# A change to a kernel

A Trainium2 kernel in raw Bass. Each change is traced through the code before it is run; then its result is given, and at the end why.

## The inputs

From the reference program:

~~~python
D_MODEL = 2048
BATCH = 1
SEQ = 256
DEPTH = 1
EPS = 1e-6
ROPE_THETA = 500000.0
GLA_HEADS = 4
GLA_DK = 128
GLA_DV = 256
GLA_LOWRANK = 16
GLA_TAU = 16.0
GLA_CHUNK = 64
NSA_HEADS = 16
NSA_GROUPS = 4
NSA_HPG = NSA_HEADS // NSA_GROUPS
NSA_DH = 128
ROPE_DIM = NSA_DH // 4
CMP_BLOCK = 32
CMP_STRIDE = 16
SLC_BLOCK = 64
SLC_TOPN = 16
WINDOW = 512
NSA_QCHUNK = 64
PEER_HEADS = 8
PEER_NKEYS = 128
PEER_EXPERTS = PEER_NKEYS * PEER_NKEYS
PEER_DKEY = 128
PEER_TOPK = 16
PEER_CHUNK = 128
NSA_Q_COLS = NSA_HEADS * NSA_DH
NSA_KV_COLS = NSA_GROUPS * NSA_DH
NSA_GATE_COLS = NSA_HEADS * 3
GLA_QK_COLS = GLA_HEADS * GLA_DK
GLA_V_COLS = GLA_HEADS * GLA_DV
MERGE_COLS = D_MODEL
IN_COLS = NSA_Q_COLS + 6 * NSA_KV_COLS + NSA_GATE_COLS + 2 * GLA_QK_COLS + 2 * GLA_V_COLS + GLA_LOWRANK + 2 * MERGE_COLS
kernel_name = "hybrid_gla_nsa_peer_block"
_drawn_inputs = setup_inputs
def setup_inputs(seed: int = 0) -> dict:
    key = jax.random.key(seed)
    ks = jax.random.split(key, 24)
    f32 = jnp.float32
    L, D = DEPTH, D_MODEL
    def nrm(k, shape, scale):
        return jax.random.normal(k, shape, f32) * scale
    offs = jax.random.randint(ks[1], (BATCH, 1), 0, 1024, dtype=jnp.int32)
    positions = offs + jnp.arange(SEQ, dtype=jnp.int32)[None, :]
    return {
        "x": nrm(ks[0], (BATCH, SEQ, D), 1.0),
        "positions": positions,
        "norm1_g": 1.0 + nrm(ks[2], (L, D), 0.02),
        "w_in": nrm(ks[3], (L, D, IN_COLS), D ** -0.5),
        "gla_w_decay": nrm(ks[4], (L, GLA_LOWRANK, GLA_QK_COLS), GLA_LOWRANK ** -0.5),
        "gla_b_decay": nrm(ks[5], (L, GLA_QK_COLS), 0.1),
        "gla_norm_g": 1.0 + nrm(ks[6], (L, GLA_DV), 0.02),
        "nsa_cmp_pos_k": nrm(ks[7], (L, CMP_BLOCK, NSA_DH), 0.02),
        "nsa_cmp_pos_v": nrm(ks[8], (L, CMP_BLOCK, NSA_DH), 0.02),
        "nsa_cmp_k_w1": nrm(ks[9], (L, CMP_BLOCK * NSA_DH, NSA_DH), (CMP_BLOCK * NSA_DH) ** -0.5),
        "nsa_cmp_k_w2": nrm(ks[10], (L, NSA_DH, NSA_DH), NSA_DH ** -0.5),
        "nsa_cmp_v_w1": nrm(ks[11], (L, CMP_BLOCK * NSA_DH, NSA_DH), (CMP_BLOCK * NSA_DH) ** -0.5),
        "nsa_cmp_v_w2": nrm(ks[12], (L, NSA_DH, NSA_DH), NSA_DH ** -0.5),
        "w_up_gla": nrm(ks[13], (L, GLA_V_COLS, D), GLA_V_COLS ** -0.5),
        "w_up_nsa": nrm(ks[14], (L, NSA_Q_COLS, D), NSA_Q_COLS ** -0.5),
        "w_out": nrm(ks[15], (L, D, D), D ** -0.5),
        "norm2_g": 1.0 + nrm(ks[16], (L, D), 0.02),
        "peer_w_q": nrm(ks[17], (L, D, PEER_HEADS * PEER_DKEY), D ** -0.5),
        "peer_sub_k1": nrm(ks[18], (L, PEER_HEADS, PEER_NKEYS, PEER_DKEY // 2), (PEER_DKEY // 2) ** -0.5),
        "peer_sub_k2": nrm(ks[19], (L, PEER_HEADS, PEER_NKEYS, PEER_DKEY // 2), (PEER_DKEY // 2) ** -0.5),
        "peer_u": nrm(ks[20], (L, PEER_EXPERTS, D), D ** -0.5),
        "peer_v": nrm(ks[21], (L, PEER_EXPERTS, D), PEER_HEADS ** -0.5),
        "final_g": 1.0 + nrm(ks[22], (D,), 0.02),
    }
def setup_inputs(seed=0):
    import zlib
    import numpy as np
    out = dict(_drawn_inputs(seed))
    spreads = {}
    factors = {'gla_norm_g': 3.463,
     'nsa_cmp_pos_k': 64.0,
     'nsa_cmp_pos_v': 18.763,
     'final_g': 8.01,
     'norm2_g': 3.212}
    for name, (base, spread) in spreads.items():
        noise = np.random.default_rng([zlib.crc32(name.encode()), seed]).standard_normal(out[name].shape)
        drawn = base * np.exp(spread * noise) if base else spread * noise
        out[name] = __import__('jax').numpy.asarray(drawn.astype(out[name].dtype))
    for name, factor in factors.items():
        out[name] = (out[name] * factor).astype(out[name].dtype)
    return out
~~~

## The kernel

This version passes the check below. Parts that the changes do not touch are left out, as marked.

~~~python
from contextlib import ExitStack
import concourse.bass as bass
import numpy as np
from concourse import mybir
F32 = mybir.dt.float32
F32R = mybir.dt.float32r
BF16 = mybir.dt.bfloat16
I32 = mybir.dt.int32
U32 = mybir.dt.uint32
ALU = mybir.AluOpType
ACT = mybir.ActivationFunctionType
AX = mybir.AxisListType
ds = bass.ds
P = 128
D = 2048
S = 256
NT = S // P
KC = D // P
NB = 512
CU = 4
UW = CU * NB
EPS = 1e-6
GLA_H, GLA_DK, GLA_DV, GLA_LR, GLA_TAU = 4, 128, 256, 16, 16.0
NSA_G, NSA_HPG, DH = 4, 4, 128
NSA_H = NSA_G * NSA_HPG
W1_SLOTS = 6
ROT = DH // 4
HALF = ROT // 2
ROPE_THETA = 500000.0
CMP_BLOCK, CMP_STRIDE = 32, 16
NCMP = (S - CMP_BLOCK) // CMP_STRIDE + 1
PEER_H, PEER_NK, PEER_DK, TOPK = 8, 128, 128, 16
SCALE = float(DH) ** -0.5
MASKED = -1e30
MASKED_MAX = -1e29
B_KCM, B_VCM, B_GQ, B_GK, B_GV, B_GR, B_KSL, B_VSL, B_KWN, B_VWN, B_NQ, B_GA, B_GB = 0, 1, 2, 3, 4, 6, 8, 9, 10, 11, 12, 16, 20
PROJ_BLOCKS = 24
A_BLOCKS = 8
UPB = KC // CU
UPG = GLA_H * GLA_DV // P // CU
U0 = PROJ_BLOCKS * UPB + 4 * (UPG + UPB) + 4 * UPB + 2 * UPB
V0 = U0 + PEER_NK
UNITS = V0 + PEER_NK
RAW = 2
SPLIT = 4
AHEAD = SPLIT - 1
LEVELS = [64, 32, 16, 8, 4, 2, 1]
NL = len(LEVELS) + 2
FIRST = 1
M_FIRST = 2
KL_POOL = 5
L128, LDIAG = len(LEVELS), len(LEVELS) + 1
ROUTES = NT * PEER_H
PICKS = PEER_H * TOPK
TB = 16
U_IT = PEER_NK // 8
I_T1, I_T2, I_T3 = 4, 8, 14
VB = 4
def hybrid_block(nc, io):
    ctx = ExitStack()
    with ctx:
        def sem(name):
            return ctx.enter_context(nc.semaphore(name))
        def place(stack, name, shape, dt=F32):
            return stack.enter_context(nc.sbuf_tensor(name, shape, dt))
        KB = 1024
        buf = {}
        def region(offset, limit, *specs):
            with ExitStack() as stack:
                if offset:
                    stack.enter_context(nc.sbuf_tensor(f"below_{specs[0][0]}", [P, offset], mybir.dt.uint8))
                size = 0
                for name, shape, *dt in specs:
                    dt = dt[0] if dt else F32
                    buf[name] = stack.enter_context(nc.sbuf_tensor(name, shape, dt))
                    size += -(-int(np.prod(shape[1:])) * (2 if dt == BF16 else 4) // 32) * 32
                assert offset + size <= limit, (specs[0][0], offset + size, limit)
        AT_W, AT_EVAC, AT_MIX, AT_YN, AT_NSA, AT_X, END = (n * KB - 192 for n in (1, 81, 89, 130, 162, 192, 208))
# ... lines 79 to 104 left out
        region(AT_EVAC, AT_MIX, ("keys", [P, PEER_H, 2 * PEER_NK]))
        region(AT_MIX, AT_MIX + 16 * KB, ("sc", [P, ROUTES, 2 * PEER_NK]))
        region(AT_NSA, AT_NSA + 8 * KB, ("qpT", [P, PEER_H, S]))
        region(AT_MIX + 16 * KB, AT_YN, ("hst", [P, 2, 4 * S]), ("hs", [P, 2, 2 * S]), ("rs_row", [P, S]), ("rt", [P, 3, ROUTES, TOPK]),
               ("gate_b", [P, TB, PEER_NK]))
        region(AT_NSA + 16 * KB, AT_X, ("rtT", [P, 3, S]), ("rt16", [P, 3, TB]),
               ("iota", [P, PEER_NK]), ("s_now", [P, 2, PEER_NK]), ("s_cut", [P, 2, PEER_NK]), ("v_top", [P, 2, TOPK]),
               ("i_top", [P, 2, TOPK], U32), ("if_top", [P, 2, TOPK]), ("cand", [P, TOPK, TOPK]), ("cand_cut", [P, TOPK, TOPK]),
               ("vals", [P, TOPK]), ("flat", [P, TOPK], U32), ("ab", [P, 2, TOPK], U32), ("abf", [P, 2, TOPK]),
               ("ones", [P, P]), ("rs_diag", [P, NT, P]), ("hot", [P, 2, TOPK, TOPK]), ("e12", [P, 2, TOPK]), ("rexp", [P, TOPK]), ("rst", [P, 4]))
        region(AT_NSA, AT_NSA + 16 * KB, ("hot1a", [P, TB, PEER_NK]), ("hot2a", [P, TB, PEER_NK]))
        region(AT_MIX, AT_MIX + 16 * KB, ("hot1b", [P, TB, PEER_NK]), ("hot2b", [P, TB, PEER_NK]))
        region(AT_EVAC, AT_MIX, ("gate_a", [P, TB, PEER_NK]))
        region(AT_MIX, AT_MIX + 16 * KB, ("h_in", [P, 2, VB, S]), ("g_tab", [P, S // TB, 2 * VB, TB]))
        region(AT_NSA, AT_NSA + 16 * KB, ("w_up", [P, 2, VB, S], F32R), ("w_low", [P, 2, VB, S], F32R))
        region(AT_YN, AT_NSA, ("out_t", [P, NT, D]))
        region(AT_MIX + 16 * KB, AT_YN, ("gf", [P, D]), ("sq_last", [P, D]))
        ident, rstd1, rstd2, stat, sq_x1, w_raw, w_hi, w_lo, evac = (buf["ident"], buf["rstd1"], buf["rstd2"], buf["stat"], buf["sq_x1"], buf["w_raw"], buf["w_hi"], buf["w_lo"], buf["evac"])
        ygT_hi, ygT_lo, ynT_hi, ynT_lo, x_nat, hT_hi, hT_lo, gates, cos_t = (buf["ygT_hi"], buf["ygT_lo"], buf["ynT_hi"], buf["ynT_lo"], buf["x_nat"], buf["hT_hi"], buf["hT_lo"], buf["gates"], buf["cos_t"])
# ... lines 124 to 127 left out
        kL, att_m, att_T, y_g, gst, qk_n, rot_n, v_n, qkT = (buf["kL"], buf["att_m"], buf["att_T"], buf["y_g"], buf["gst"], buf["qk_n"], buf["rot_n"], buf["v_n"], buf["qkT"])
        g_n, vc_n, sm, smc, mx, nmx, sums, wts, pT = (buf["g_n"], buf["vc_n"], buf["sm"], buf["smc"], buf["mx"], buf["nmx"], buf["sums"], buf["wts"], buf["pT"])
        pcT, mT_hi, mT_lo, g2, gab, qpT, keys, sc, hst = (buf["pcT"], buf["mT_hi"], buf["mT_lo"], buf["g2"], buf["gab"], buf["qpT"], buf["keys"], buf["sc"], buf["hst"])
        hs, rs_row, rt, gate_a, gate_b, rtT, rt16, iota, s_now = (buf["hs"], buf["rs_row"], buf["rt"], buf["gate_a"], buf["gate_b"], buf["rtT"], buf["rt16"], buf["iota"], buf["s_now"])
        s_cut, v_top, i_top, if_top, cand, cand_cut, vals, flat, ab = (buf["s_cut"], buf["v_top"], buf["i_top"], buf["if_top"], buf["cand"], buf["cand_cut"], buf["vals"], buf["flat"], buf["ab"])
        abf, hot, e12, rexp, rst, hot1a, hot2a, hot1b, hot2b, h_in = (buf["abf"], buf["hot"], buf["e12"], buf["rexp"], buf["rst"], buf["hot1a"], buf["hot2a"], buf["hot1b"], buf["hot2b"], buf["h_in"])
        g_tab, w_up, w_low, out_t, gf, sq_last = (buf["g_tab"], buf["w_up"], buf["w_low"], buf["out_t"], buf["gf"], buf["sq_last"])
        hots = ((hot1a, hot2a), (hot1b, hot2b))
        glr, newton, ones, rs_diag = buf["glr"], buf["newton"], buf["ones"], buf["rs_diag"]
        mrg = evac
        h2T = buf["h2T"]
        zT = kvT_c[:, 0, :, :].rearrange("p g t -> p (g t)")
        zA = kvT_c[:, 1, :, :].rearrange("p g t -> p (g t)")
        psum = ctx.enter_context(nc.psum_tensor("psum", [P, 8, NB], F32))
        hid = nc.dram_tensor("hid_scratch", [PEER_NK // 4, P, 4 * S], F32, kind="Internal").ap()
        tab = nc.dram_tensor("tab_scratch", [S // TB, P, PEER_NK, TB], F32, kind="Internal").ap()
        proj = nc.dram_tensor("proj_scratch", [PROJ_BLOCKS, P, NT, NB], F32, kind="Internal").ap()
        def sems(*names):
            return [sem(n) for n in names]
# ... lines 147 to 153 left out
        hi_done, lo_done, unit_done, evac_done = sems("hi_done", "lo_done", "unit_done", "evac_done")
# ... lines 155 to 168 left out
        x1_done, sq2, xg2_done, xt_done, x_hi, x_lo, ms2_done, sq2_done, rs2_done, h2_done = sems(
            "x1_done", "sq2", "xg2_done", "xg2_turned", "x_hi", "x_lo", "ms2_done", "sq2_done", "rs2_done", "h2_done")
        qpt_out, sc_done, sc_out, keys_in, iota_in, gf_in = sems("queryT_out", "sc_done", "sc_out", "keys_in", "iota_in", "gf_in")
        rsd_done, rs_row_done, rs_row_out, r_vals, r_exp, routed = sems(
            "rs_diag_done", "rs_row_done", "rs_row_out", "r_vals", "r_exp", "routed")
        hid_cross, hid_summed, hid_scaled, hid_gelu = sems("hid_cross", "hid_summed", "hid_scaled", "hid_gelu")
        hid_st = sems("hid_stored0", "hid_stored1")
        rt_turned, rt_out, rt16_done, hot1_done, hot2_done, tab_done, tab_out = sems(
            "rt_turned", "rt_out", "rt16_done", "hot1_done", "hot2_done", "tab_done", "tab_out")
        tab_st = sems("tab_stored0", "tab_stored1")
        v_in, prod_done, wup_done, wlow_done, acc_done = sems("v_operands_in", "prod_done", "w_up_done", "w_low_done", "acc_done")
        x2_done, fsq, fms, frs, out_done, out_st = sems("x2_done", "fsq", "fms", "frs", "out_done", "out_stored")
        block = ctx.enter_context(nc.Block())
        def wait_alone(eng, s, value):
            eng.wait_ge(s, value)
            eng.nop(nofuse=True)
# ... lines 185 to 216 left out
        def _(pool):
# ... lines 218 to 295 left out
            def v_load(i):
                pool.dma_start(h_in[:, :, :, :].rearrange("p a c t -> p a (c t)"),
                               hid[ds(i * 2, 2), :, :].rearrange("a p n -> p a n")).then_inc(v_in, 16)
                pool.dma_start(g_tab[:, :, :, :], tab[:, :, ds(i * 2 * VB, 2 * VB), :].rearrange("b p c t -> p b c t")).then_inc(v_in, 16)
            def hidden_scale(m, q):
                wait_alone(pool, hid_summed, m + 1)
                both = hs[:, q, :].rearrange("p (a t) -> p a t", a=2)
                pool.tensor_tensor(both, both, rs_row[:, None, :].to_broadcast([P, 2, S]), ALU.mult).then_inc(hid_scaled, 1)
            pool.wait_ge(rs_row_out, 1)
            with pool.Fori(0, I_T3 + 1) as i:
                for j in range(4):
                    hidden_scale(i * 4 + j, j % 2)
            pool.wait_ge(tab_done, S // TB)
            pool.wait_ge(hid_st[0], 16 * (I_T3 - 1))
            pool.wait_ge(hid_st[1], 16 * (I_T3 - 1))
            pool.wait_ge(tab_st[0], 16 * 10)
            pool.wait_ge(tab_st[1], 16 * 6)
            v_load(0)
            for m in range(4 * (I_T3 + 1), 4 * U_IT):
                hidden_scale(m, m % 2)
            pool.wait_ge(hid_st[0], 16 * U_IT)
            pool.wait_ge(hid_st[1], 16 * U_IT)
            pool.dma_start(gf[:, :], io["gf"].partition_broadcast(P)).then_inc(gf_in, 16)
            with pool.Fori(1, PEER_NK // (2 * VB)) as i:
                wait_alone(pool, wlow_done, i * 2)
                v_load(i)
        @block.scalar
        def _(act):
            for s in (g_sig, g_yhi, o_hi, pt_a, m_hi, x_hi):
                act.sem_inc(s, FIRST)
# ... lines 326 to 517 left out
            def route_exp(u):
                act.wait_ge(r_vals, u + 1)
                act.activation(rexp[:, :], vals[:, :], ACT.Exp, bias=rst[:, 0:1], accum_out=rst[:, 1:2]).then_inc(r_exp, 1)
            def table_out(tb, half, prior):
                act.wait_ge(tab_done, tb + 1)
                if prior is not None:
                    act.wait_ge(tab_st[half], 16 * prior)
                dst = (gate_a, gate_b)[half]
                act.activation(dst[:, :, :].rearrange("p a b -> p (a b)").rearrange("p (c t) -> p t c", t=TB),
                               psum[:, 4:8, :].rearrange("p b (t c) -> p (b t) c", c=PEER_NK), ACT.Copy).then_inc(tab_out, 1)
                act.wait_ge(tab_out, tb + 1)
                dram = tab[tb] if isinstance(tb, int) else tab[ds(tb, 1), :, :, :].rearrange("a p c t -> p (a c) t")
                act.dma_start(dram, dst[:, :, :].rearrange("p a b -> p (a b)").rearrange("p (c t) -> p c t", t=TB)).then_inc(tab_st[half], 16)
            def picks_out(t):
                act.wait_ge(rt_turned, t + 1)
                act.activation(rtT[:, :, t * P:(t + 1) * P], psum[:, 4, 0:3 * P].rearrange("p (w n) -> p w n", w=3), ACT.Copy).then_inc(rt_out, 1)
            def hidden_out(i, j):
                m, half = i * 4 + j, j // 2
                act.wait_ge(hid_scaled, m + 1)
                if j % 2 == 0 and not (isinstance(i, int) and i == 0):
                    act.wait_ge(hid_st[half], i * 16)
                o = (j % 2) * 2 * S
                act.activation(hst[:, half, o:o + 2 * S], hs[:, j % 2, :], ACT.Gelu_apprx_tanh).then_inc(hid_gelu, 1)
                if j % 2 == 1:
                    act.wait_ge(hid_gelu, m + 1)
                    dst = hid[2 * i + half] if isinstance(i, int) else hid[ds(i * 2 + half, 1), :, :].rearrange("a p n -> p (a n)")
                    act.dma_start(dst, hst[:, half, :]).then_inc(hid_st[half], 16)
            def hidden(i, routes=False, tile=None, one=False, two=False):
                for k in range(8):
# ... lines 547 to 551 left out
                    if k % 2 == 1:
                        m, j = i * 4 + k // 2, k // 2
                        act.wait_ge(unit_done, i * 8 + (U0 + k + 1))
                        if not (isinstance(i, int) and m < 2):
                            act.wait_ge(hid_gelu, m - 1)
                        act.activation(hs[:, j % 2, :].rearrange("p (a t) -> p a t", a=2), psum[:, 2 * (j % 2):2 * (j % 2) + 2, S:2 * S], ACT.Copy).then_inc(hid_cross, 1)
                        if j:
                            hidden_out(i, j - 1)
                        elif not (isinstance(i, int) and i == 0):
                            hidden_out(i - 1, 3)
                    if k == 6 and one:
                        first = isinstance(i, int) and i == I_T1
                        table_out(i - I_T1, 0, None if first else i - I_T1)
                    if k % 4 == 3 and two:
                        j, half = i - I_T2, k // 4
                        first = isinstance(i, int) and i == I_T2
                        prior = j + (I_T2 - I_T1) if half == 0 else None if first else j
                        table_out(j * 2 + (I_T2 - I_T1 + half), half, prior)
                    if k == 4 and isinstance(i, int) and i == U_IT - 1:
                        weights_upper(0, 0)
            def weights_upper(m, half):
                act.wait_ge(prod_done, m + 1)
                act.activation(w_up[:, half, :, :], h_in[:, half, :, :], ACT.Copy).then_inc(wup_done, 1)
            hidden(0, routes=True)
            with act.Fori(1, I_T1) as i:
                hidden(i, routes=True)
# ... lines 578 to 586 left out
            def experts_out(i, last=False):
                for k in range(8):
                    if not (last and k + AHEAD >= 8):
                        hi(i * 8 + (V0 + k + AHEAD), k + AHEAD)
                    if k == 0:
                        weights_upper(i * 2 + 1, 1)
                    if k == 4 and not last:
                        weights_upper(i * 2 + 2, 0)
            experts_out(0)
            with act.Fori(1, PEER_NK // 8 - 1) as i:
                experts_out(i)
            experts_out(PEER_NK // 8 - 1, True)
            for t in range(NT):
                act.wait_ge(x2_done, t + 1)
                act.activation(sq_last[:, :], x_nat[:, t, :], ACT.Square, accum_out=stat[:, t:t + 1]).then_inc(fsq, 1)
# ... lines 602 to 604 left out
        def _(pe):
# ... lines 606 to 879 left out
            def hidden(i, tile=None, one=False, two=False):
                for k in range(8):
# ... lines 882 to 887 left out
                    s = k % SPLIT
                    for c in range(KC):
                        uh, ul = w_hi[:, s, c * P:(c + 1) * P], w_lo[:, s, c * P:(c + 1) * P]
                        pe.matmul(psum[:, k % 4, :], uh, h2T[:, c, :, :].rearrange("p a t -> p (a t)"), start=c == 0, stop=False, skip_group_check=True)
                        ins = pe.matmul(psum[:, k % 4, S:2 * S], ul, h2T[:, c, 0, :], start=False, stop=c == KC - 1, skip_group_check=True)
                    ins.then_inc(unit_done, 1)
                    if k == 0 and tile is not None:
                        turn_picks(tile)
                    if k == 5 and one:
                        table(i - I_T1, 0, 0 if isinstance(i, int) and i == I_T1 else i - I_T1)
                    if k % 4 == 2 and two:
                        tb = i * 2 + (k // 4 - I_T2 - I_T1)
                        table(tb, k // 4, tb)
            def turn_picks(t):
                pe.wait_ge(routed, PEER_H * (t + 1))
                if t:
                    pe.wait_ge(tab_out, I_T2 - I_T1)
                for w in range(3):
                    ins = pe.transpose(psum[:, 4, w * P:(w + 1) * P], rt[:, w, t * PEER_H:(t + 1) * PEER_H, :].rearrange("p u k -> p (u k)"), ident[:, :])
                ins.then_inc(rt_turned, 1)
            def table(tb, half, prior):
                pe.wait_ge(hot1_done, tb + 1)
                pe.wait_ge(hot2_done, tb + 1)
                if not (isinstance(prior, int) and prior == 0):
                    pe.wait_ge(tab_out, prior)
                for j in range(TB):
                    ins = pe.matmul(psum[:, 4 + j // 4, (j % 4) * P:(j % 4 + 1) * P], hots[half][0][:, j, :], hots[half][1][:, j, :], start=True, stop=True, skip_group_check=True)
                ins.then_inc(tab_done, 1)
            pe.wait_ge(rs_row_out, 1)
            hidden(0)
# ... lines 918 to 937 left out
            def experts(i, ks=range(8)):
                for k in ks:
# ... lines 940 to 943 left out
                        pe.wait_ge(wlow_done, i * 2 + (k // VB + 1))
                    first = isinstance(i, int) and i == 0 and k == 0
                    if first:
                        pe.wait_ge(tab_out, S // TB)
                    products(k, 1, first)
                    if first:
                        pe.wait_ge(hid_summed, PEER_NK // 2)
# ... lines 951 to 957 left out
            pe.wait_ge(wlow_done, 2 * U_IT)
            for t in range(NT):
                for k in range(VB, 8):
                    ins = products(k, t, last=k == 7)
                ins.then_inc(acc_done, 1)
        @block.vector
        def _(dve):
# ... lines 965 to 1221 left out
            ROUTE = 20
# ... lines 1223 to 1252 left out
                    dve.wait_ge(r_exp, u + 1)
                    step(dve.reciprocal(rst[:, 2:3], rst[:, 1:2]))
                    dve.tensor_scalar(rt[:, 2, ds(u, 1), :].rearrange("p u k -> p (u k)"), rexp[:, :], rst[:, 2:3], None, ALU.mult).then_inc(routed, 1)
            def picks_hot(tb, half, prior, parts=range(5)):
                hot1, hot2 = hots[half]
                for part in parts:
                    if part == 0:
                        if prior is not None:
                            dve.wait_ge(hot2_done, tb)
                            dve.wait_ge(tab_done, prior)
                        dve.tensor_copy(rt16[:, :, :], rtT[:, :, ds(tb * TB, TB)]).then_inc(rt16_done, 1)
                        dve.wait_ge(rt16_done, tb + 1)
                        dve.tensor_tensor(hot1[:, :, :], iota[:, None, :].to_broadcast([P, TB, PEER_NK]),
                                          rt16[:, 0, :, None].to_broadcast([P, TB, PEER_NK]), ALU.is_equal).then_inc(hot1_done, 1)
                    else:
                        for j in range((part - 1) * TB // 4, part * TB // 4):
                            ins = dve.tensor_scalar(hot2[:, j, :], iota[:, :], rt16[:, 1, j:j + 1], rt16[:, 2, j:j + 1], ALU.is_equal, ALU.mult)
                        if part == 4:
                            ins.then_inc(hot2_done, 1)
            def weights(m, half):
                x = h_in[:, half, :, :]
                dve.tensor_tensor(x.rearrange("p c (b t) -> p c b t", t=TB), x.rearrange("p c (b t) -> p c b t", t=TB),
                                  g_tab[:, :, half * VB:(half + 1) * VB, :].rearrange("p b c t -> p c b t"), ALU.mult).then_inc(prod_done, 1)
                dve.wait_ge(wup_done, m + 1)
                dve.tensor_tensor(w_low[:, half, :, :], x, w_up[:, half, :, :].bitcast(F32), ALU.subtract).then_inc(wlow_done, 1)
            def hidden(i, routes=False, one=False, two=False):
                for k in range(8):
                    if routes:
                        route(i * 2 + k // 4, k % 4)
                    if k < 5 and one:
                        first = isinstance(i, int) and i == I_T1
                        if first and k == 0:
                            dve.wait_ge(rt_out, 1)
                        picks_hot(i - I_T1, 0, None if first else i - I_T1, [k])
                    if k % 4 == 0 and two:
                        tb = i * 2 + (k // 4 - I_T2 - I_T1)
                        first = isinstance(i, int) and i == I_T2
                        if first and k == 0:
                            dve.wait_ge(rt_out, 2)
                        picks_hot(tb, k // 4, I_T2 - I_T1 if first else tb - 1)
                    lo(i * 8 + (U0 + k + AHEAD), k + AHEAD)
                    if k % 2 == 1:
                        m = i * 4 + k // 2
                        q = k // 2 % 2
                        dve.wait_ge(hid_cross, m + 1)
                        both = hs[:, q, :].rearrange("p (a t) -> p a t", a=2)
                        dve.tensor_tensor(both, both, psum[:, 2 * q:2 * q + 2, 0:S], ALU.add).then_inc(hid_summed, 1)
                    if k == 4 and isinstance(i, int) and i == U_IT - 1:
                        dve.wait_ge(v_in, 32)
                        weights(0, 0)
# ... lines 1303 to 1320 left out
            def experts_out(i, last=False):
                for k in range(8):
                    if not (last and k + AHEAD >= 8):
                        lo(i * 8 + (V0 + k + AHEAD), k + AHEAD)
                    if k == 0:
                        dve.wait_ge(unit_done, i * 8 + V0)
                        weights(i * 2 + 1, 1)
                    if k == 4 and not last:
                        dve.wait_ge(unit_done, i * 8 + (V0 + 4))
                        dve.wait_ge(v_in, i * 32 + 64)
                        weights(i * 2 + 2, 0)
            experts_out(0)
            with dve.Fori(1, PEER_NK // 8 - 1) as i:
                experts_out(i)
            experts_out(PEER_NK // 8 - 1, True)
            dve.wait_ge(gf_in, 16)
            for t in range(NT):
                dve.wait_ge(acc_done, t + 1)
# ... lines 1339 to 1345 left out
ROUND = float(3 << 22)
TWO_PI = (6.28125, 0.0019350051879882812, float(2 * np.pi - 6.28125 - 0.0019350051879882812))
# ... lines 1348 to 1366 left out
def _layout(a):
# ... lines 1368 to 1377 left out
    keys = np.zeros((P, PEER_H, 2 * PEER_NK), np.float32)
# ... lines 1379 to 1381 left out
    return {
# ... lines 1383 to 1385 left out
        "posT": np.stack([a["nsa_cmp_pos_k"][0], a["nsa_cmp_pos_v"][0]]).transpose(2, 0, 1),
        "w1": w1.transpose(0, 1, 3, 2, 4).reshape(8, DH, CMP_BLOCK // 4, DH),
        "w2": np.stack([a["nsa_cmp_k_w2"][0], a["nsa_cmp_v_w2"][0]], axis=1),
        "gla_g": a["gla_norm_g"], "g2": a["norm2_g"], "gf": a["final_g"][None, :], "keys": keys,
    }
def kernel(**inputs):
    import concourse.bacc as bacc
# ... lines 1393 to 1396 left out
    io = {name: nc.dram_tensor(f"in_{name}", arrays[f"in_{name}"].shape, mybir.dt.from_np(arrays[f"in_{name}"].dtype), kind="ExternalInput").ap()
          for name in laid}
    io["out"] = nc.dram_tensor("out_0", (S, D), F32, kind="ExternalOutput").ap()
# ... lines 1400 to 1403 left out
~~~

## The check

Each version is built for the chip and then run in the instruction-level simulator with its race detector on. The run must end, and the outputs must be finite and agree with the reference within bounds. A version can fail by a data race, a semaphore race, a deadlock, NaN or inf, wrong values, a read of memory that it has not written, or a refusal by the build. The simulator fills memory that was never written with NaN and refuses most reads of bytes that still belong to an earlier tile. The race detector takes semaphore waits and drains, with what follows from them, as order. Queue order serves between TensorE's matmuls and transposes, except in the row-tile case below; on another engine it does not order a compute instruction's write after an earlier compute instruction's read, whatever the distance. It also counts as data races, when nothing orders them, two engines on one PSUM bank and 32-partition quadrant, reads included; two matmuls from different row tiles of one tiling mode into one bank and quadrant; and two Pool instructions in which different Q7 cores both read or both write the same 16 partitions, the cores being counted from each operand's start partition. A wait on an engine's compute instruction covers its earlier compute instructions. Most reads of SBUF or PSUM bytes last written under another tensor's name are refused, padding included.

## Change 1, to the kernel above

~~~diff
--- before.py
+++ after.py
@@ -53,8 +53,14 @@
 ROUTES = NT * PEER_H
 PICKS = PEER_H * TOPK
 TB = 16
+G = 32
+NU = S - G
+TAB0 = G // TB
+NTAB = NU // TB
+RING = 4
+GJ = PICKS * G // P
 U_IT = PEER_NK // 8
-I_T1, I_T2, I_T3 = 4, 8, 14
+I_T1, I_T2, I_T3 = 4, 8, 13
 VB = 4
 def hybrid_block(nc, io):
     ctx = ExitStack()
@@ -105,17 +111,20 @@
         region(AT_EVAC, AT_MIX, ("keys", [P, PEER_H, 2 * PEER_NK]))
         region(AT_MIX, AT_MIX + 16 * KB, ("sc", [P, ROUTES, 2 * PEER_NK]))
         region(AT_NSA, AT_NSA + 8 * KB, ("qpT", [P, PEER_H, S]))
-        region(AT_MIX + 16 * KB, AT_YN, ("hst", [P, 2, 4 * S]), ("hs", [P, 2, 2 * S]), ("rs_row", [P, S]), ("rt", [P, 3, ROUTES, TOPK]),
-               ("gate_b", [P, TB, PEER_NK]))
+        region(AT_MIX + 16 * KB, AT_MIX + 32 * KB, ("hst", [P, 2, 4 * NU]), ("hs", [P, 2, 2 * NU]), ("rs_row", [P, S]), ("rt", [P, 3, ROUTES, TOPK]))
         region(AT_NSA + 16 * KB, AT_X, ("rtT", [P, 3, S]), ("rt16", [P, 3, TB]),
                ("iota", [P, PEER_NK]), ("s_now", [P, 2, PEER_NK]), ("s_cut", [P, 2, PEER_NK]), ("v_top", [P, 2, TOPK]),
                ("i_top", [P, 2, TOPK], U32), ("if_top", [P, 2, TOPK]), ("cand", [P, TOPK, TOPK]), ("cand_cut", [P, TOPK, TOPK]),
                ("vals", [P, TOPK]), ("flat", [P, TOPK], U32), ("ab", [P, 2, TOPK], U32), ("abf", [P, 2, TOPK]),
-               ("ones", [P, P]), ("rs_diag", [P, NT, P]), ("hot", [P, 2, TOPK, TOPK]), ("e12", [P, 2, TOPK]), ("rexp", [P, TOPK]), ("rst", [P, 4]))
+               ("ones", [P, P]), ("rs_diag", [P, NT, P]), ("hot", [P, 2, TOPK, TOPK]), ("e12", [P, 2, TOPK]), ("rexp", [P, TOPK]), ("rst", [P, 4]),
+               ("gsel", [P, 3, GJ]), ("gidx_f", [P, 2, GJ]), ("gidx", [P, 2, GJ], U32), ("dots", [P, GJ]), ("hid_g", [P, GJ]), ("wts_g", [P, GJ]), ("rs_g", [P, 1]))
         region(AT_NSA, AT_NSA + 16 * KB, ("hot1a", [P, TB, PEER_NK]), ("hot2a", [P, TB, PEER_NK]))
-        region(AT_MIX, AT_MIX + 16 * KB, ("hot1b", [P, TB, PEER_NK]), ("hot2b", [P, TB, PEER_NK]))
+        region(AT_EVAC, AT_MIX, ("x_rep", [P, D]))
+        region(AT_EVAC, AT_MIX, ("y_acc", [P, D]))
+        region(AT_YN, AT_NSA, ("ring", [P, RING, D]))
+        region(AT_X - 2 * KB, AT_X, ("sel", [P, P]))
         region(AT_EVAC, AT_MIX, ("gate_a", [P, TB, PEER_NK]))
-        region(AT_MIX, AT_MIX + 16 * KB, ("h_in", [P, 2, VB, S]), ("g_tab", [P, S // TB, 2 * VB, TB]))
+        region(AT_MIX, AT_MIX + 16 * KB, ("h_in", [P, 2, VB, NU]), ("g_tab", [P, NTAB, 2 * VB, TB]))
         region(AT_NSA, AT_NSA + 16 * KB, ("w_up", [P, 2, VB, S], F32R), ("w_low", [P, 2, VB, S], F32R))
         region(AT_YN, AT_NSA, ("out_t", [P, NT, D]))
         region(AT_MIX + 16 * KB, AT_YN, ("gf", [P, D]), ("sq_last", [P, D]))
@@ -128,19 +137,21 @@
         kL, att_m, att_T, y_g, gst, qk_n, rot_n, v_n, qkT = (buf["kL"], buf["att_m"], buf["att_T"], buf["y_g"], buf["gst"], buf["qk_n"], buf["rot_n"], buf["v_n"], buf["qkT"])
         g_n, vc_n, sm, smc, mx, nmx, sums, wts, pT = (buf["g_n"], buf["vc_n"], buf["sm"], buf["smc"], buf["mx"], buf["nmx"], buf["sums"], buf["wts"], buf["pT"])
         pcT, mT_hi, mT_lo, g2, gab, qpT, keys, sc, hst = (buf["pcT"], buf["mT_hi"], buf["mT_lo"], buf["g2"], buf["gab"], buf["qpT"], buf["keys"], buf["sc"], buf["hst"])
-        hs, rs_row, rt, gate_a, gate_b, rtT, rt16, iota, s_now = (buf["hs"], buf["rs_row"], buf["rt"], buf["gate_a"], buf["gate_b"], buf["rtT"], buf["rt16"], buf["iota"], buf["s_now"])
+        hs, rs_row, rt, gate_a, rtT, rt16, iota, s_now = (buf["hs"], buf["rs_row"], buf["rt"], buf["gate_a"], buf["rtT"], buf["rt16"], buf["iota"], buf["s_now"])
         s_cut, v_top, i_top, if_top, cand, cand_cut, vals, flat, ab = (buf["s_cut"], buf["v_top"], buf["i_top"], buf["if_top"], buf["cand"], buf["cand_cut"], buf["vals"], buf["flat"], buf["ab"])
-        abf, hot, e12, rexp, rst, hot1a, hot2a, hot1b, hot2b, h_in = (buf["abf"], buf["hot"], buf["e12"], buf["rexp"], buf["rst"], buf["hot1a"], buf["hot2a"], buf["hot1b"], buf["hot2b"], buf["h_in"])
+        abf, hot, e12, rexp, rst, hot1a, hot2a, h_in = (buf["abf"], buf["hot"], buf["e12"], buf["rexp"], buf["rst"], buf["hot1a"], buf["hot2a"], buf["h_in"])
         g_tab, w_up, w_low, out_t, gf, sq_last = (buf["g_tab"], buf["w_up"], buf["w_low"], buf["out_t"], buf["gf"], buf["sq_last"])
-        hots = ((hot1a, hot2a), (hot1b, hot2b))
+        gsel, gidx_f, gidx, dots, hid_g, wts_g, rs_g = (buf["gsel"], buf["gidx_f"], buf["gidx"], buf["dots"], buf["hid_g"], buf["wts_g"], buf["rs_g"])
+        x_rep, y_acc, ring, sel = buf["x_rep"], buf["y_acc"], buf["ring"], buf["sel"]
+        hg = g2
         glr, newton, ones, rs_diag = buf["glr"], buf["newton"], buf["ones"], buf["rs_diag"]
         mrg = evac
         h2T = buf["h2T"]
         zT = kvT_c[:, 0, :, :].rearrange("p g t -> p (g t)")
         zA = kvT_c[:, 1, :, :].rearrange("p g t -> p (g t)")
         psum = ctx.enter_context(nc.psum_tensor("psum", [P, 8, NB], F32))
-        hid = nc.dram_tensor("hid_scratch", [PEER_NK // 4, P, 4 * S], F32, kind="Internal").ap()
-        tab = nc.dram_tensor("tab_scratch", [S // TB, P, PEER_NK, TB], F32, kind="Internal").ap()
+        hid = nc.dram_tensor("hid_scratch", [PEER_NK // 4, P, 4 * NU], F32, kind="Internal").ap()
+        tab = nc.dram_tensor("tab_scratch", [NTAB, P, PEER_NK, TB], F32, kind="Internal").ap()
         proj = nc.dram_tensor("proj_scratch", [PROJ_BLOCKS, P, NT, NB], F32, kind="Internal").ap()
         def sems(*names):
             return [sem(n) for n in names]
@@ -175,7 +186,11 @@
         hid_st = sems("hid_stored0", "hid_stored1")
         rt_turned, rt_out, rt16_done, hot1_done, hot2_done, tab_done, tab_out = sems(
             "rt_turned", "rt_out", "rt16_done", "hot1_done", "hot2_done", "tab_done", "tab_out")
-        tab_st = sems("tab_stored0", "tab_stored1")
+        tab_st = sem("tab_stored")
+        rep_in, hg_done, gidx_done, dots_done, hidg_done, zero_done, sel_done, y_done = sems(
+            "rep_in", "hg_done", "gidx_done", "dots_done", "hidg_done", "zero_done", "sel_done", "y_done")
+        ring_in = sems(*(f"ring_in{k}" for k in range(RING)))
+        ring_used = sem("ring_used")
         v_in, prod_done, wup_done, wlow_done, acc_done = sems("v_operands_in", "prod_done", "w_up_done", "w_low_done", "acc_done")
         x2_done, fsq, fms, frs, out_done, out_st = sems("x2_done", "fsq", "fms", "frs", "out_done", "out_stored")
         block = ctx.enter_context(nc.Block())
@@ -300,25 +315,44 @@
             def hidden_scale(m, q):
                 wait_alone(pool, hid_summed, m + 1)
                 both = hs[:, q, :].rearrange("p (a t) -> p a t", a=2)
-                pool.tensor_tensor(both, both, rs_row[:, None, :].to_broadcast([P, 2, S]), ALU.mult).then_inc(hid_scaled, 1)
+                pool.tensor_tensor(both, both, rs_row[:, None, G:S].to_broadcast([P, 2, NU]), ALU.mult).then_inc(hid_scaled, 1)
+            def gather(n):
+                j = n % GJ
+                rows = io["u_rows"] if n < GJ else io["w_units"].rearrange("a p n -> (a p) n")
+                if n >= RING:
+                    pool.wait_ge(ring_used, n - RING + 1)
+                pool.indirect_dma_start(ring[:, n % RING, :], None, rows,
+                                        bass.IndirectOffsetOnAxis(ap=gidx[:, n // GJ, j:j + 1], axis=0)).then_inc(ring_in[n % RING], 16)
+            pool.wait_ge(x1_done, 4)
+            pool.wait_ge(sc_done, 2)
+            for g in range(P // G):
+                pool.dma_start(x_rep[g * G:(g + 1) * G, :], x_nat[0:G, 0, :]).then_inc(rep_in, 16)
+            pool.wait_ge(rep_in, 16 * (P // G))
+            pool.wait_ge(xg2_done, 4)
+            pool.tensor_tensor(hg[:, :], g2[:, :], x_rep[:, :], ALU.mult).then_inc(hg_done, 1)
             pool.wait_ge(rs_row_out, 1)
             with pool.Fori(0, I_T3 + 1) as i:
                 for j in range(4):
                     hidden_scale(i * 4 + j, j % 2)
-            pool.wait_ge(tab_done, S // TB)
+            pool.wait_ge(routed, ROUTES)
             pool.wait_ge(hid_st[0], 16 * (I_T3 - 1))
             pool.wait_ge(hid_st[1], 16 * (I_T3 - 1))
-            pool.wait_ge(tab_st[0], 16 * 10)
-            pool.wait_ge(tab_st[1], 16 * 6)
+            pool.wait_ge(tab_st, 16 * NTAB)
             v_load(0)
             for m in range(4 * (I_T3 + 1), 4 * U_IT):
                 hidden_scale(m, m % 2)
             pool.wait_ge(hid_st[0], 16 * U_IT)
             pool.wait_ge(hid_st[1], 16 * U_IT)
             pool.dma_start(gf[:, :], io["gf"].partition_broadcast(P)).then_inc(gf_in, 16)
-            with pool.Fori(1, PEER_NK // (2 * VB)) as i:
-                wait_alone(pool, wlow_done, i * 2)
+            pool.wait_ge(unit_done, V0)
+            pool.wait_ge(gidx_done, 1)
+            for n in range(RING):
+                gather(n)
+            for i in range(1, PEER_NK // (2 * VB)):
+                pool.wait_ge(wlow_done, i * 2)
                 v_load(i)
+                for n in range(4 * i, 4 * i + 4):
+                    gather(n)
         @block.scalar
         def _(act):
             for s in (g_sig, g_yhi, o_hi, pt_a, m_hi, x_hi):
@@ -518,16 +552,18 @@
             def route_exp(u):
                 act.wait_ge(r_vals, u + 1)
                 act.activation(rexp[:, :], vals[:, :], ACT.Exp, bias=rst[:, 0:1], accum_out=rst[:, 1:2]).then_inc(r_exp, 1)
-            def table_out(tb, half, prior):
+            def table_out(tb):
                 act.wait_ge(tab_done, tb + 1)
-                if prior is not None:
-                    act.wait_ge(tab_st[half], 16 * prior)
-                dst = (gate_a, gate_b)[half]
+                if isinstance(tb, int) and tb == 0:
+                    act.wait_ge(hg_done, 1)
+                else:
+                    act.wait_ge(tab_st, tb * 16)
+                dst = gate_a
                 act.activation(dst[:, :, :].rearrange("p a b -> p (a b)").rearrange("p (c t) -> p t c", t=TB),
                                psum[:, 4:8, :].rearrange("p b (t c) -> p (b t) c", c=PEER_NK), ACT.Copy).then_inc(tab_out, 1)
                 act.wait_ge(tab_out, tb + 1)
                 dram = tab[tb] if isinstance(tb, int) else tab[ds(tb, 1), :, :, :].rearrange("a p c t -> p (a c) t")
-                act.dma_start(dram, dst[:, :, :].rearrange("p a b -> p (a b)").rearrange("p (c t) -> p c t", t=TB)).then_inc(tab_st[half], 16)
+                act.dma_start(dram, dst[:, :, :].rearrange("p a b -> p (a b)").rearrange("p (c t) -> p c t", t=TB)).then_inc(tab_st, 16)
             def picks_out(t):
                 act.wait_ge(rt_turned, t + 1)
                 act.activation(rtT[:, :, t * P:(t + 1) * P], psum[:, 4, 0:3 * P].rearrange("p (w n) -> p w n", w=3), ACT.Copy).then_inc(rt_out, 1)
@@ -536,8 +572,8 @@
                 act.wait_ge(hid_scaled, m + 1)
                 if j % 2 == 0 and not (isinstance(i, int) and i == 0):
                     act.wait_ge(hid_st[half], i * 16)
-                o = (j % 2) * 2 * S
-                act.activation(hst[:, half, o:o + 2 * S], hs[:, j % 2, :], ACT.Gelu_apprx_tanh).then_inc(hid_gelu, 1)
+                o = (j % 2) * 2 * NU
+                act.activation(hst[:, half, o:o + 2 * NU], hs[:, j % 2, :], ACT.Gelu_apprx_tanh).then_inc(hid_gelu, 1)
                 if j % 2 == 1:
                     act.wait_ge(hid_gelu, m + 1)
                     dst = hid[2 * i + half] if isinstance(i, int) else hid[ds(i * 2 + half, 1), :, :].rearrange("a p n -> p (a n)")
@@ -554,24 +590,20 @@
                         act.wait_ge(unit_done, i * 8 + (U0 + k + 1))
                         if not (isinstance(i, int) and m < 2):
                             act.wait_ge(hid_gelu, m - 1)
-                        act.activation(hs[:, j % 2, :].rearrange("p (a t) -> p a t", a=2), psum[:, 2 * (j % 2):2 * (j % 2) + 2, S:2 * S], ACT.Copy).then_inc(hid_cross, 1)
+                        act.activation(hs[:, j % 2, :].rearrange("p (a t) -> p a t", a=2), psum[:, 2 * (j % 2):2 * (j % 2) + 2, NU:2 * NU], ACT.Copy).then_inc(hid_cross, 1)
                         if j:
                             hidden_out(i, j - 1)
                         elif not (isinstance(i, int) and i == 0):
                             hidden_out(i - 1, 3)
                     if k == 6 and one:
-                        first = isinstance(i, int) and i == I_T1
-                        table_out(i - I_T1, 0, None if first else i - I_T1)
+                        table_out(i - I_T1)
                     if k % 4 == 3 and two:
-                        j, half = i - I_T2, k // 4
-                        first = isinstance(i, int) and i == I_T2
-                        prior = j + (I_T2 - I_T1) if half == 0 else None if first else j
-                        table_out(j * 2 + (I_T2 - I_T1 + half), half, prior)
+                        table_out(i * 2 + (k // 4 - I_T2 - I_T1))
                     if k == 4 and isinstance(i, int) and i == U_IT - 1:
                         weights_upper(0, 0)
             def weights_upper(m, half):
                 act.wait_ge(prod_done, m + 1)
-                act.activation(w_up[:, half, :, :], h_in[:, half, :, :], ACT.Copy).then_inc(wup_done, 1)
+                act.activation(w_up[:, half, :, G:S], h_in[:, half, :, :], ACT.Copy).then_inc(wup_done, 1)
             hidden(0, routes=True)
             with act.Fori(1, I_T1) as i:
                 hidden(i, routes=True)
@@ -593,9 +625,13 @@
                     if k == 4 and not last:
                         weights_upper(i * 2 + 2, 0)
             experts_out(0)
-            with act.Fori(1, PEER_NK // 8 - 1) as i:
+            with act.Fori(1, U_IT // 2) as i:
                 experts_out(i)
-            experts_out(PEER_NK // 8 - 1, True)
+            act.wait_ge(dots_done, 1)
+            act.activation(hid_g[:, :], dots[:, :], ACT.Gelu_apprx_tanh, scale=rs_g[:, 0:1]).then_inc(hidg_done, 1)
+            with act.Fori(U_IT // 2, U_IT - 1) as i:
+                experts_out(i)
+            experts_out(U_IT - 1, True)
             for t in range(NT):
                 act.wait_ge(x2_done, t + 1)
                 act.activation(sq_last[:, :], x_nat[:, t, :], ACT.Square, accum_out=stat[:, t:t + 1]).then_inc(fsq, 1)
@@ -888,16 +924,15 @@
                     s = k % SPLIT
                     for c in range(KC):
                         uh, ul = w_hi[:, s, c * P:(c + 1) * P], w_lo[:, s, c * P:(c + 1) * P]
-                        pe.matmul(psum[:, k % 4, :], uh, h2T[:, c, :, :].rearrange("p a t -> p (a t)"), start=c == 0, stop=False, skip_group_check=True)
-                        ins = pe.matmul(psum[:, k % 4, S:2 * S], ul, h2T[:, c, 0, :], start=False, stop=c == KC - 1, skip_group_check=True)
+                        pe.matmul(psum[:, k % 4, 0:2 * NU].rearrange("p (a t) -> p a t", a=2), uh, h2T[:, c, :, G:S], start=c == 0, stop=False, skip_group_check=True)
+                        ins = pe.matmul(psum[:, k % 4, NU:2 * NU], ul, h2T[:, c, 0, G:S], start=False, stop=c == KC - 1, skip_group_check=True)
                     ins.then_inc(unit_done, 1)
                     if k == 0 and tile is not None:
                         turn_picks(tile)
                     if k == 5 and one:
-                        table(i - I_T1, 0, 0 if isinstance(i, int) and i == I_T1 else i - I_T1)
+                        table(i - I_T1)
                     if k % 4 == 2 and two:
-                        tb = i * 2 + (k // 4 - I_T2 - I_T1)
-                        table(tb, k // 4, tb)
+                        table(i * 2 + (k // 4 - I_T2 - I_T1))
             def turn_picks(t):
                 pe.wait_ge(routed, PEER_H * (t + 1))
                 if t:
@@ -905,13 +940,13 @@
                 for w in range(3):
                     ins = pe.transpose(psum[:, 4, w * P:(w + 1) * P], rt[:, w, t * PEER_H:(t + 1) * PEER_H, :].rearrange("p u k -> p (u k)"), ident[:, :])
                 ins.then_inc(rt_turned, 1)
-            def table(tb, half, prior):
+            def table(tb):
                 pe.wait_ge(hot1_done, tb + 1)
                 pe.wait_ge(hot2_done, tb + 1)
-                if not (isinstance(prior, int) and prior == 0):
-                    pe.wait_ge(tab_out, prior)
+                if not (isinstance(tb, int) and tb == 0):
+                    pe.wait_ge(tab_out, tb)
                 for j in range(TB):
-                    ins = pe.matmul(psum[:, 4 + j // 4, (j % 4) * P:(j % 4 + 1) * P], hots[half][0][:, j, :], hots[half][1][:, j, :], start=True, stop=True, skip_group_check=True)
+                    ins = pe.matmul(psum[:, 4 + j // 4, (j % 4) * P:(j % 4 + 1) * P], hot1a[:, j, :], hot2a[:, j, :], start=True, stop=True, skip_group_check=True)
                 ins.then_inc(tab_done, 1)
             pe.wait_ge(rs_row_out, 1)
             hidden(0)
@@ -944,7 +979,8 @@
                         pe.wait_ge(wlow_done, i * 2 + (k // VB + 1))
                     first = isinstance(i, int) and i == 0 and k == 0
                     if first:
-                        pe.wait_ge(tab_out, S // TB)
+                        pe.wait_ge(tab_out, NTAB)
+                        pe.wait_ge(zero_done, 2)
                     products(k, 1, first)
                     if first:
                         pe.wait_ge(hid_summed, PEER_NK // 2)
@@ -958,7 +994,12 @@
             pe.wait_ge(wlow_done, 2 * U_IT)
             for t in range(NT):
                 for k in range(VB, 8):
-                    ins = products(k, t, last=k == 7)
+                    ins = products(k, t, last=t == 1 and k == 7)
+                if t == 0:
+                    pe.wait_ge(y_done, 1)
+                    pe.wait_ge(sel_done, 2)
+                    for q in range(4):
+                        ins = pe.matmul(psum[:, q, :], sel[:, :], y_acc[:, q * NB:(q + 1) * NB], start=False, stop=True, skip_group_check=True)
                 ins.then_inc(acc_done, 1)
         @block.vector
         def _(dve):
@@ -1253,14 +1294,14 @@
                     dve.wait_ge(r_exp, u + 1)
                     step(dve.reciprocal(rst[:, 2:3], rst[:, 1:2]))
                     dve.tensor_scalar(rt[:, 2, ds(u, 1), :].rearrange("p u k -> p (u k)"), rexp[:, :], rst[:, 2:3], None, ALU.mult).then_inc(routed, 1)
-            def picks_hot(tb, half, prior, parts=range(5)):
-                hot1, hot2 = hots[half]
+            def picks_hot(tb, parts=range(5)):
+                hot1, hot2 = hot1a, hot2a
                 for part in parts:
                     if part == 0:
-                        if prior is not None:
+                        if not (isinstance(tb, int) and tb == 0):
                             dve.wait_ge(hot2_done, tb)
-                            dve.wait_ge(tab_done, prior)
-                        dve.tensor_copy(rt16[:, :, :], rtT[:, :, ds(tb * TB, TB)]).then_inc(rt16_done, 1)
+                            dve.wait_ge(tab_done, tb)
+                        dve.tensor_copy(rt16[:, :, :], rtT[:, :, ds(tb * TB + G, TB)]).then_inc(rt16_done, 1)
                         dve.wait_ge(rt16_done, tb + 1)
                         dve.tensor_tensor(hot1[:, :, :], iota[:, None, :].to_broadcast([P, TB, PEER_NK]),
                                           rt16[:, 0, :, None].to_broadcast([P, TB, PEER_NK]), ALU.is_equal).then_inc(hot1_done, 1)
@@ -1269,12 +1310,52 @@
                             ins = dve.tensor_scalar(hot2[:, j, :], iota[:, :], rt16[:, 1, j:j + 1], rt16[:, 2, j:j + 1], ALU.is_equal, ALU.mult)
                         if part == 4:
                             ins.then_inc(hot2_done, 1)
+            def gather_rows():
+                dve.wait_ge(routed, ROUTES)
+                for g in range(P // G):
+                    p = slice(g * G, (g + 1) * G)
+                    dve.tensor_copy(gsel[p, :, :], rt[0:G, :, 2 * g:2 * g + 2, :].rearrange("p w u k -> p w (u k)"))
+                    ins = dve.tensor_copy(rs_g[p, :], rstd2[0:G, 0:1])
+                step(ins)
+                dve.scalar_tensor_tensor(gidx_f[:, 0, :], gsel[:, 0, :], float(PEER_NK), gsel[:, 1, :], ALU.mult, ALU.add)
+                step(dve.scalar_tensor_tensor(gidx_f[:, 1, :], gsel[:, 1, :], float(PEER_NK), gsel[:, 0, :], ALU.mult, ALU.add))
+                step(dve.tensor_scalar(gidx_f[:, 1, :], gidx_f[:, 1, :], float(V0 * P), None, ALU.add))
+                dve.tensor_copy(gidx[:, :, :], gidx_f[:, :, :]).then_inc(gidx_done, 1)
+                dve.wait_ge(tab_done, NTAB)
+                dve.memset(w_up[:, :, :, 0:G].bitcast(F32), 0.0).then_inc(zero_done, 1)
+                dve.memset(w_low[:, :, :, 0:G].bitcast(F32), 0.0).then_inc(zero_done, 1)
+                dve.memset(sel[:, :], 0.0).then_inc(sel_done, 1)
+                dve.wait_ge(sel_done, 1)
+                dve.tensor_reduce(sel[:, 0:G], ident[:, :].rearrange("p (g c) -> p c g", c=G), AX.X, ALU.add).then_inc(sel_done, 1)
+            def gathered(n):
+                j, slot = n % GJ, n % RING
+                dve.wait_ge(ring_in[slot], 16 * (n // RING + 1))
+                if n == 0:
+                    dve.wait_ge(hg_done, 1)
+                if n == GJ:
+                    dve.wait_ge(hidg_done, 1)
+                    step(dve.tensor_tensor(wts_g[:, :], hid_g[:, :], gsel[:, 2, :], ALU.mult))
+                    dve.wait_ge(tab_st, 16 * NTAB)
+                if n < GJ:
+                    ins = dve.tensor_tensor_reduce(ring[:, slot, :], ring[:, slot, :], hg[:, :], 1.0, 0.0, ALU.mult, ALU.add, dots[:, j:j + 1])
+                    ins.then_inc(ring_used, 1)
+                    if j == GJ - 1:
+                        dve.wait_ge(ring_used, GJ)
+                        dve.sem_inc(dots_done, 1)
+                elif j == 0:
+                    dve.tensor_scalar(y_acc[:, :], ring[:, slot, :], wts_g[:, 0:1], None, ALU.mult).then_inc(ring_used, 1)
+                else:
+                    dve.wait_ge(ring_used, n)
+                    dve.scalar_tensor_tensor(y_acc[:, :], ring[:, slot, :], wts_g[:, j:j + 1], y_acc[:, :], ALU.mult, ALU.add).then_inc(ring_used, 1)
+                    if j == GJ - 1:
+                        dve.wait_ge(ring_used, 2 * GJ)
+                        dve.sem_inc(y_done, 1)
             def weights(m, half):
                 x = h_in[:, half, :, :]
                 dve.tensor_tensor(x.rearrange("p c (b t) -> p c b t", t=TB), x.rearrange("p c (b t) -> p c b t", t=TB),
                                   g_tab[:, :, half * VB:(half + 1) * VB, :].rearrange("p b c t -> p c b t"), ALU.mult).then_inc(prod_done, 1)
                 dve.wait_ge(wup_done, m + 1)
-                dve.tensor_tensor(w_low[:, half, :, :], x, w_up[:, half, :, :].bitcast(F32), ALU.subtract).then_inc(wlow_done, 1)
+                dve.tensor_tensor(w_low[:, half, :, G:S], x, w_up[:, half, :, G:S].bitcast(F32), ALU.subtract).then_inc(wlow_done, 1)
             def hidden(i, routes=False, one=False, two=False):
                 for k in range(8):
                     if routes:
@@ -1283,20 +1364,22 @@
                         first = isinstance(i, int) and i == I_T1
                         if first and k == 0:
                             dve.wait_ge(rt_out, 1)
-                        picks_hot(i - I_T1, 0, None if first else i - I_T1, [k])
+                        picks_hot(i - I_T1, [k])
                     if k % 4 == 0 and two:
                         tb = i * 2 + (k // 4 - I_T2 - I_T1)
                         first = isinstance(i, int) and i == I_T2
                         if first and k == 0:
                             dve.wait_ge(rt_out, 2)
-                        picks_hot(tb, k // 4, I_T2 - I_T1 if first else tb - 1)
+                        picks_hot(tb)
                     lo(i * 8 + (U0 + k + AHEAD), k + AHEAD)
                     if k % 2 == 1:
                         m = i * 4 + k // 2
                         q = k // 2 % 2
                         dve.wait_ge(hid_cross, m + 1)
                         both = hs[:, q, :].rearrange("p (a t) -> p a t", a=2)
-                        dve.tensor_tensor(both, both, psum[:, 2 * q:2 * q + 2, 0:S], ALU.add).then_inc(hid_summed, 1)
+                        dve.tensor_tensor(both, both, psum[:, 2 * q:2 * q + 2, 0:NU], ALU.add).then_inc(hid_summed, 1)
+                    if k == 0 and isinstance(i, int) and i == I_T3:
+                        gather_rows()
                     if k == 4 and isinstance(i, int) and i == U_IT - 1:
                         dve.wait_ge(v_in, 32)
                         weights(0, 0)
@@ -1329,10 +1412,10 @@
                         dve.wait_ge(unit_done, i * 8 + (V0 + 4))
                         dve.wait_ge(v_in, i * 32 + 64)
                         weights(i * 2 + 2, 0)
-            experts_out(0)
-            with dve.Fori(1, PEER_NK // 8 - 1) as i:
-                experts_out(i)
-            experts_out(PEER_NK // 8 - 1, True)
+                    if k % 2 == 1:
+                        gathered(4 * i + k // 2)
+            for i in range(U_IT):
+                experts_out(i, i == U_IT - 1)
             dve.wait_ge(gf_in, 16)
             for t in range(NT):
                 dve.wait_ge(acc_done, t + 1)
@@ -1386,7 +1469,7 @@
         "posT": np.stack([a["nsa_cmp_pos_k"][0], a["nsa_cmp_pos_v"][0]]).transpose(2, 0, 1),
         "w1": w1.transpose(0, 1, 3, 2, 4).reshape(8, DH, CMP_BLOCK // 4, DH),
         "w2": np.stack([a["nsa_cmp_k_w2"][0], a["nsa_cmp_v_w2"][0]], axis=1),
-        "gla_g": a["gla_norm_g"], "g2": a["norm2_g"], "gf": a["final_g"][None, :], "keys": keys,
+        "gla_g": a["gla_norm_g"], "u_rows": a["peer_u"][0], "g2": a["norm2_g"], "gf": a["final_g"][None, :], "keys": keys,
     }
 def kernel(**inputs):
     import concourse.bacc as bacc
~~~

### Trace

1. The diff, hunk by hunk.
   - Constants: G=32, NU=224, NTAB=14, RING=4, GJ=128*32/128=32, I_T3 14→13.
   - Regions: `hst`/`hs` shrink and `gate_b`, `hot1b`, `hot2b` go. New are `gsel`…`rs_g`, `x_rep`, `y_acc`, `ring`, and `sel` at `AT_X - 2 * KB`. `h_in`/`g_tab` shrink, and `hg` is `g2`.
   - DRAM: `hid` and `tab` shrink. Semaphores: one `tab_st`, plus `rep_in` … `ring_used`.
   - Pool: `x_rep` copies, the `hg` product, 64 gathers, changed waits before `v_load(0)`.
   - Scalar: `table_out` on one buffer, NU slices, a Gelu for `hid_g`.
   - TensorE: NU columns, a single hot pair, a `zero_done` wait, four `sel` matmuls into banks 0-3.
   - Vector: `picks_hot` offset by G, `gather_rows`, `gathered`, an unrolled expert loop.
   - Host: `u_rows`.

2. Table schedule. With `one`, i=4..7 gives tb 0..3. With `two`, tb=2i+(k//4)-12, so i=8 gives 4,5 and i=12 gives 12,13. That is 14 tables, equal to NTAB, and stops before I_T3=13. `table(tb)` waits `tab_out >= tb`, and `picks_hot` waits `hot2_done` and `tab_done >= tb` before rewriting the pair. `table_out` waits `tab_st >= 16*tb` before refilling `gate_a`. The single-buffer chain closes for tb=0, 4 and 13. The calls of `hidden` are partly left out.

3. Could the shrunken hidden phase mix columns? `psum[:, k%4, 0:448]` viewed as [P,2,224] takes `h2T[:, c, :, G:S]`. The correction adds to 224:448, Scalar copies 224:448, and Vector adds 0:224. The shapes agree, and 448 fp32 fit one bank.

4. Pool before `v_load(0)`. Its Fori covers m=0..55, then it waits `hid_st >= 192` (i=0..11), `tab_st >= 224` and `routed >= 16`. Does m=56 come too late? Table 13 is stored at i=12 and needs no scale beyond m=51, so these waits are met. `routed` covers Vector's reads of `sc`, whose bytes `h_in` takes. `tab_st` covers every table that `g_tab` reads.

5. `gf` grows past `hst`, which is now 2*4*224*4=7168 bytes, so its 8192 bytes take 1024 of `hs`. The load waits both `hid_st` at 256, after every Gelu read of `hs`. Closed.

6. Gather ring. Prologue n=0..3. Trip i=1 waits `wlow_done >= 2`, loads, then gathers 4..7 on `ring_used >= 1..4`. Trip 15 gathers 60..63 on `ring_used >= 57..60`. Vector consumes 4i+k//2 at k=1,3,5,7, so the uses that trip i needs come in trip i-1. `v_load(i)` precedes those gathers, so Vector's `v_in` wait at k=4 is served. At n=32 Vector waits `hidg_done`; Scalar gives it after its trip 7, needing `dots_done` from n=31. There is no cycle. The indices stay below 2^24: V0=272 and V0*P=34816, exact in fp32.

7. Does `hg` survive? It sits in `g2`, whose region is among the omitted lines. The new limit `AT_MIX + 32 * KB` on the `hst` region is consistent with space kept above it, but the placement is not printed. `x_rep` feeds `hg`; `table_out(0)` waits `hg_done` before `gate_a` takes those bytes.

8. Space of the routing region, from AT_NSA+16 KB to AT_X, which is 14336 bytes. Per partition, cumulative:
   - `rtT` 3072, `rt16` 3264, `iota` 3776, `s_now` 4800, `s_cut` 5824;
   - `v_top` 5952, `i_top` 6080, `if_top` 6208, `cand` 7232, `cand_cut` 8256;
   - `vals` 8320, `flat` 8384, `ab` 8512, `abf` 8640, `ones` 9152;
   - `rs_diag` 10176, `hot` 12224, `e12` 12352, `rexp` 12416, `rst` 12448 (16 padded to 32).

   The new names follow: `gsel` 384 → 12832, `gidx_f` 13088, `gidx` 13344, `dots` 13472, `hid_g` 13600, `wts_g` 13728, `rs_g` 13760. This fits, so the assertion passes.

9. Where does `sel` lie? AT_X-2 KB is offset 14336-2048=12288 in that same region, and [P,128] fp32 takes 512 bytes: 12288..12800. Each `region` opens its own stack, so nothing objects to an overlap. `sel` covers the end of `e12`, all of `rexp` and `rst`, and bytes 12448..12800 of `gsel`. Within `gsel`, plane 0 is 12448..12576, plane 1 is 12576..12704 and plane 2 is 12704..12832. So `sel` covers planes 0 and 1 and columns 0..23 of plane 2.

10. Are those bytes dead when `sel` is written? In `gather_rows` the order is: copy into `gsel`, `step(ins)`, form `gidx_f` from planes 0 and 1 (stepped), cast to `gidx`, then `dve.memset(sel[:, :], 0.0)` and the `tensor_reduce` into `sel[:, 0:G]`. Planes 0 and 1 are finished by then, and so are `e12`, `rexp` and `rst`, since `routed >= 16` was awaited. Plane 2, the routing weights, is read later: `gathered(32)` runs `dve.tensor_tensor(wts_g[:, :], hid_g[:, :], gsel[:, 2, :], ALU.mult)`. That is expert trip i=8, k=1. No printed line writes `gsel` again.

11. Could that read be harmless? Columns 0..23 of `gsel[:, 2, :]` hold memset zeros, last written under the name `sel`. The check refuses most reads of bytes last written under another name. Were it allowed, 24 of 32 weights per partition would be zero, so values would be wrong as well. Is it a race instead? The `gsel` writes and reads were stepped before the memset, and `sel_done >= 1` is awaited before the reduce on the same engine, ahead of the later read. The order exists; the contents are wrong.

12. Remaining places. The w_up/w_low memsets wait `tab_done >= 14`, after TensorE's last read of the hot pair. TensorE waits `zero_done` 2 before its first products. `sel` as lhsT maps partition g*32+r to token r, and `y_acc` follows `tab_st` 224, so `gate_a` is stored. `ring` overlies `out_t`, which is written after `acc_done`, behind `y_done`. The float32 view used for zeroing float32r tiles is not settled by the Trainium skill.

13. Weighing: the `sel`/`gsel` overlap is met on every schedule once the 33rd gathered row is consumed. Nothing certain was found before it. Omitted lines (the `hidden` calls, the place of `g2`) leave only possible faults. The forecast is a refused read of `gsel` bytes that belong to `sel`, with wrong values as the consequence if it were let through.

Verdict before the run: it reads memory that it has not written, or goes out of bounds (chance of passing: 4 in 100).

### Result

The version read memory that it had not written, or went out of bounds.

~~~text
RuntimeError: Attempt to read data for sbuf tensor gsel (id: 131) accessed memory that's potentially conflicting with
  - sel (line 81, 
~~~

## Trying a fix

Steps 9 to 11 found it: the message's refused `gsel` (id 131) read is the `wts_g` product, and `sel`, placed by line 81, covers bytes 12448..12800 of `gsel`. `sel` needs 512 bytes clear of the live routing tiles; 13760..14336 is free below `AT_X`.

~~~diff
--- before.py
+++ after.py
@@ -123,5 +123,5 @@
         region(AT_EVAC, AT_MIX, ("y_acc", [P, D]))
         region(AT_YN, AT_NSA, ("ring", [P, RING, D]))
-        region(AT_X - 2 * KB, AT_X, ("sel", [P, P]))
+        region(AT_X - KB // 2, AT_X, ("sel", [P, P]))
         region(AT_EVAC, AT_MIX, ("gate_a", [P, TB, PEER_NK]))
         region(AT_MIX, AT_MIX + 16 * KB, ("h_in", [P, 2, VB, NU]), ("g_tab", [P, NTAB, 2 * VB, TB]))
~~~

`sel` now takes offsets 13824..14336, above `rs_g`, which ends at 13760, and exactly below `AT_X`. The memset and reduce therefore spare `gsel` plane 2, and the `region` assertion still holds. Left-out regions may touch the new bytes, and the second half of the gathers, the `y_acc` sums and the `sel` matmuls have not been shown to pass, so a second fault may have been hidden. The ordering there looks closed. Chance of passing: 80 in 100.

The patched version passed the check.

The pass confirms that `sel` in the last 512 bytes below `AT_X` disturbs no read that the check follows, and that the later gathers and `sel` matmuls hold in the simulator; the patched version was not run on a chip. It cures the fault and gives up nothing of the change. One reading is inferred: the message names no instruction, though the `wts_g` product is the only printed read of `gsel` after the memset.

## Why change 1 failed

The deciding rule is the check's: most reads of SBUF or PSUM bytes last written under another tensor's name are refused, this read of `gsel` among them. The assert in `region` tests only the region's own limit, so the overlap builds. Before the change there was no `sel`, and the routing tiles had no `gsel` behind `rst`. By the code, a chip would be harmed too: 24 of 32 weights per partition would be zero and the gathered tokens' output wrong (not run).

The trace in hindsight. The forecast was right. Steps 8 to 11 decided it, and recounted, their sizes, the 24 columns and the trip i=8, k=1 hold. Steps 2, 7 and 12 leaned on left-out lines: the `hidden` calls, the place of `g2`, and the writes to `out_t`. The patched version keeps `hg = g2`, the zeroing through `bitcast(F32)`, the ring and the table schedule, and it passed, so for the simulator those doubts are settled; for the chip they stay open.

To carry over. When a change places a new buffer by a hand-picked offset inside a region that holds other tensors, add up the region's bytes and check, for each pair of tensors that overlap, whether one is read after the other's write without having been written again in between.
